# A change to a kernel

A Trainium2 kernel in Tile. Each change is traced through the code before it is run; then its result is given, and at the end why.

## The inputs

From the reference program:

~~~python
D_MODEL = 1024
BATCH = 1
SEQ = 256
DEPTH = 2
GRID_W = 64
CTX_LEN = 256
EPS = 1e-6
CONV_CH = 512
CONV_WIDTH = 31
N_HEADS = 8
HEAD_DIM = 64
V_DIM = 2 * HEAD_DIM
QK_W = N_HEADS * 2 * HEAD_DIM
ATTN_W = N_HEADS * V_DIM
Q_BLOCK = 128
ROPE_BASE = 10000.0
POOL_CH = 512
POOL_WINDOWS = (2, 4, 8, 16)
POOL_GROUP = POOL_CH // len(POOL_WINDOWS)
N_BRANCH = 3
D_FF = -(-(8 * D_MODEL) // (3 * 256)) * 256
N_MOD = 6
COL_A = 0
COL_Q = COL_A + 2 * CONV_CH
COL_K = COL_Q + QK_W
COL_V = COL_K + QK_W
COL_P = COL_V + ATTN_W
COL_G = COL_P + POOL_CH
IN_W = COL_G + N_BRANCH * D_MODEL
kernel_name = "hybrid_conv_diffattn_pool_dit_block"
_drawn_inputs = setup_inputs
def setup_inputs(seed: int = 0) -> dict:
    key = jax.random.key(seed)
    ks = jax.random.split(key, 32)
    f32 = jnp.float32
    nrm = lambda k, shape, s: jax.random.normal(k, shape, f32) * s
    gain = lambda k, shape: 1.0 + 0.02 * jax.random.normal(k, shape, f32)
    L = DEPTH
    return {
        "x": nrm(ks[0], (BATCH, SEQ, D_MODEL), 1.0),
        "c": nrm(ks[1], (BATCH, D_MODEL), 1.0),
        "ctx": nrm(ks[2], (BATCH, CTX_LEN, D_MODEL), 1.0),
        "c_ctx": nrm(ks[3], (D_MODEL,), 1.0),
        "w_mod": nrm(ks[4], (L, D_MODEL, N_MOD * D_MODEL), 0.5 * D_MODEL ** -0.5),
        "b_mod": nrm(ks[5], (L, N_MOD * D_MODEL), 0.02),
        "g_pre_mix": gain(ks[6], (L, D_MODEL)),
        "g_post_mix": gain(ks[7], (L, D_MODEL)),
        "w_in": nrm(ks[8], (L, D_MODEL, IN_W), D_MODEL ** -0.5),
        "b_gate": nrm(ks[9], (L, N_BRANCH * D_MODEL), 0.02),
        "conv_w": nrm(ks[10], (L, CONV_WIDTH, CONV_CH), CONV_WIDTH ** -0.5),
        "conv_b": nrm(ks[11], (L, CONV_CH), 0.02),
        "conv_ln_g": gain(ks[12], (L, CONV_CH)),
        "conv_ln_b": nrm(ks[13], (L, CONV_CH), 0.02),
        "w_conv_out": nrm(ks[14], (L, CONV_CH, D_MODEL), CONV_CH ** -0.5),
        "lam_q1": nrm(ks[15], (L, HEAD_DIM), 0.1),
        "lam_k1": nrm(ks[16], (L, HEAD_DIM), 0.1),
        "lam_q2": nrm(ks[17], (L, HEAD_DIM), 0.1),
        "lam_k2": nrm(ks[18], (L, HEAD_DIM), 0.1),
        "subln_g": gain(ks[19], (L, V_DIM)),
        "w_attn_out": nrm(ks[20], (L, ATTN_W, D_MODEL), ATTN_W ** -0.5),
        "w_pool_group": nrm(ks[21], (L, len(POOL_WINDOWS), POOL_GROUP, POOL_GROUP), POOL_GROUP ** -0.5),
        "pool_scale": 1.0 + 0.1 * jax.random.normal(ks[22], (L, POOL_CH), f32),
        "w_pool_out": nrm(ks[23], (L, POOL_CH, D_MODEL), POOL_CH ** -0.5),
        "w_out": nrm(ks[24], (L, D_MODEL, D_MODEL), D_MODEL ** -0.5),
        "g_pre_ffn": gain(ks[25], (L, D_MODEL)),
        "g_post_ffn": gain(ks[26], (L, D_MODEL)),
        "w_ffn_in": nrm(ks[27], (L, D_MODEL, 2 * D_FF), D_MODEL ** -0.5),
        "w_ffn_out": nrm(ks[28], (L, D_FF, D_MODEL), D_FF ** -0.5),
    }
def setup_inputs(seed=0):
    import zlib
    import numpy as np
    out = dict(_drawn_inputs(seed))
    spreads = {}
    factors = {'g_pre_mix': 5.967,
     'g_post_mix': 6.734,
     'b_gate': 8.0,
     'conv_b': 7.842,
     'conv_ln_g': 8.0,
     'conv_ln_b': 8.0,
     'lam_q1': 6.421,
     'lam_k1': 7.343,
     'lam_q2': 6.376,
     'lam_k2': 5.691,
     'subln_g': 8.0,
     'g_pre_ffn': 4.916,
     'g_post_ffn': 7.072}
    for name, (base, spread) in spreads.items():
        noise = np.random.default_rng([zlib.crc32(name.encode()), seed]).standard_normal(out[name].shape)
        drawn = base * np.exp(spread * noise) if base else spread * noise
        out[name] = __import__('jax').numpy.asarray(drawn.astype(out[name].dtype))
    for name, factor in factors.items():
        out[name] = (out[name] * factor).astype(out[name].dtype)
    return out
~~~

## The kernel

This version passes the check below. Parts that the changes do not touch are left out, as marked.

~~~python
import math
from collections import deque
from contextlib import ExitStack
import numpy as np
import concourse.bass as bass
import concourse.bacc as bacc
import concourse.tile as tile
from concourse import mybir
from concourse.bass_utils import run_bass_kernel_spmd
F32 = mybir.dt.float32
F32R = mybir.dt.float32r
AF = mybir.ActivationFunctionType
ALU = mybir.AluOpType
AX = mybir.AxisListType
PSUM = bass.MemoryType.PSUM
P = 128
D = 1024
KC = D // P
SEQ = 256
CTX = 256
NT = SEQ + CTX
DEPTH = 2
EPS = 1e-6
CONV_CH = 512
NCC = CONV_CH // P
CONV_W = 31
NH = 8
HD = 64
GRID_W = 64
# ... lines 30 to 38 left out
UW = 1024
O_BM = 0
O_GM = 48
O_GF = 56
O_BG = 64
O_CW = 88
O_CB = O_CW + NCC * CONV_W
O_LG = O_CB + 4
O_LB = O_LG + 4
O_SG = O_LB + 4
O_PS = O_SG + 1
NS = O_PS + 4
C_ID = 0
C_COS = 128
C_SIN = C_COS + SEQ
C_SEL = C_SIN + SEQ
C_OH = C_SEL + 2
C_ONE = C_OH + 63
C_EDGE = C_ONE + 1
NCONST = C_EDGE + 64
# ... lines 59 to 71 stand in the diff
        for name, gofs in (("po", 2 * D), ("co", 0)):
            for n in range(KC):
                order.append(("in", l, COL_G + gofs + n * P))
                if n % 2 == 0:
                    order.append((name, l, n // 2))
        for hf in range(2):
            order += [("wo", l, hf, kp) for kp in range(4)]
        for i in range(NFF):
            order += [("fi", l, i * P), ("fi", l, DFF + i * P)]
        for hf in range(2):
            order += [("fo", l, hf, kp) for kp in range(NFF // 2)]
    return order
def lay_unit(key, w):
    kind, l = key[0], key[1]
    if kind in ("in", "fi", "ao"):
        m = w[{"in": "w_in", "fi": "w_ffn_in", "ao": "w_attn_out"}[kind]][l]
        c = key[2] * P if kind == "ao" else key[2]
        return m[:, c:c + P].reshape(KC, P, P).transpose(1, 0, 2).reshape(P, UW)
    if kind in ("po", "co"):
        m = w[{"po": "w_pool_out", "co": "w_conv_out"}[kind]][l]
# ... lines 92 to 98 left out
    hf, kp = key[2], key[3]
# ... lines 100 to 107 left out
def lay_consts():
# ... lines 109 to 111 left out
    row = (tok // GRID_W).astype(np.float32)
    col = (tok % GRID_W).astype(np.float32)
    half = HD // 2
# ... lines 115 to 131 left out
def lay_params(w):
    prm = np.zeros((DEPTH, P, NS), np.float32)
# ... lines 134 to 143 left out
    prm[:, :, O_LG:O_LG + 4] = cm(w["conv_ln_g"], 4)
    prm[:, :, O_LB:O_LB + 4] = cm(w["conv_ln_b"], 4)
    prm[:, :, O_SG] = w["subln_g"]
    prm[:, :, O_PS:O_PS + 4] = cm(w["pool_scale"], 4)
    return prm
def lay_mod(w):
    m = w["w_mod"].reshape(DEPTH, 2, 4, P, 24, 256)
    return np.ascontiguousarray(m.transpose(0, 4, 1, 3, 2, 5)).reshape(
        DEPTH * 48, P, UW)
class Net:
    def __init__(self, ctx, tc, io):
        self.tc, self.nc, self.io = tc, tc.nc, io
        self.sb = ctx.enter_context(tc.tile_pool(name="sb", bufs=1))
        self.pp = ctx.enter_context(tc.tile_pool(name="pp", bufs=1, space=PSUM))
        self.dr = ctx.enter_context(tc.tile_pool(name="dr", bufs=1,
                                                 space=bass.MemoryType.DRAM))
        self.order = weight_order()
        self.prepped = deque()
        self.ui = 0
# ... lines 163 to 170 stand in the diff
        return self.sb.tile(shape, dt, tag=tag, name=f"{tag}{self.k}",
# ... lines 172 to 181 stand in the diff
    def prep(self):
        nc = self.nc
        key = self.order[self.pi]
        n = 512 if key[0] == "grp" else UW
        raw = self.t("raw", [P, UW])
        nc.sync.dma_start(out=raw[:, :n], in_=self.io["w"][self.pi, :, :n])
        hi = self.t("hi", [P, UW], F32R)
        lo = self.t("lo", [P, UW], F32R)
        nc.scalar.activation(hi[:, :n], raw[:, :n], AF.Copy)
        nc.vector.tensor_tensor(out=lo[:, :n], in0=raw[:, :n],
                                in1=hi[:, :n].bitcast(F32), op=ALU.subtract)
        self.prepped.append((key, hi, lo))
        self.pi += 1
    def unit(self, *key):
        while self.pi < len(self.order) and self.pi <= self.ui + self.AHEAD:
            self.prep()
        k, hi, lo = self.prepped.popleft()
        assert k == key, (k, key)
        self.ui += 1
        return hi, lo
    def step(self, n):
        while n > 0 and self.bg:
            self.bg.popleft()()
            n -= 1
    def drain(self):
        self.step(len(self.bg))
    def mm3(self, out, s, m, start, stop):
        (sh, sl), (mh, ml) = s, m
        mm = self.nc.tensor.matmul
        mm(out, sh, mh, start=start, stop=False)
        mm(out, sh, ml, start=False, stop=False)
        mm(out, sl, mh, start=False, stop=stop)
    def gemm_cm(self, out, u, acts, t0, t1, base=0):
        hi, lo = u
        n = len(acts)
        for k in range(n):
            c = slice((base + k) * P, (base + k + 1) * P)
            ah, al = acts[k]
            self.mm3(out, (hi[:, c], lo[:, c]), (ah[:, t0:t1], al[:, t0:t1]),
                     k == 0, k == n - 1)
    def split(self, hi, lo, src, lo_eng=None):
# ... lines 223 to 241 stand in the diff
            col = slice(part * 256, part * 256 + 256)
            for v in range(2 if l < DEPTH - 1 else 1):
                G = self.G[l, j, v]
                nc.tensor.matmul(ps[:, 256:512],
                                 self.sel[:, v:v + 1].to_broadcast([P, P]), rows,
                                 start=True, stop=True)
                rb = self.t("row", [P, 512])
                post = "g_post_mix" if j == 2 else "g_post_ffn"
                nc.sync.dma_start(
                    out=rb[:, 0:256],
                    in_=self.io["b_mod"][l:l + 1, j * D + col.start:j * D + col.stop]
                    .to_broadcast([P, 256]))
                nc.sync.dma_start(out=rb[:, 256:512],
                                  in_=self.io[post][l:l + 1, col].to_broadcast([P, 256]))
                nc.vector.tensor_tensor(out=G[:, col], in0=ps[:, 256:512],
                                        in1=rb[:, 0:256], op=ALU.add)
                nc.vector.tensor_tensor(out=G[:, col], in0=G[:, col], in1=rb[:, 256:512],
                                        op=ALU.mult)
            return
# ... lines 261 to 281 stand in the diff
            self.modv[l, j] = self.sb.tile([P, KC, 2], F32, tag=f"modv{j}",
                                           name=f"modv{l}_{j}", bufs=2)
    def new_G(self, l, j):
        for v in range(2 if l < DEPTH - 1 else 1):
            self.G[l, j, v] = self.t("G", [P, D])
    def load_params(self, l):
        nc = self.nc
        prm = self.sb.tile([P, NS], F32, tag="prm", name=f"prm{l}", bufs=2)
        nc.sync.dma_start(out=prm, in_=self.io["prm"][l])
        self.prm[l] = prm
    def rstd(self, ss, n, bias=None):
        r = self.st()
        self.nc.scalar.activation(r, ss, AF.Sqrt, scale=1.0 / n,
                                  bias=self.eps if bias is None else bias)
        self.nc.vector.reciprocal(out=r, in_=r)
        return r
    def stats(self, x, junk):
        nc = self.nc
        ss = self.st(2)
# ... lines 301 to 305 left out
    def affine_half(self, l, js, jc, H, tt, xs, i):
        nc = self.nc
        v = 0 if tt < 2 else 1
        S, sh = self.modv[l, jc], self.modv[l, js]
# ... lines 310 to 313 left out
        for c in range(4):
            kc = 4 * i + c
# ... lines 316 to 319 left out
            else:
                nc.scalar.activation(xs[i][:, sl], pt[:, sl], AF.Identity,
                                     scale=S[:, kc, v:v + 1], bias=sh[:, kc, v:v + 1])
        hi = H[0][i][:, :, tt * P:(tt + 1) * P]
        lo = H[1][i][:, :, tt * P:(tt + 1) * P]
        src = xs[i].rearrange("p (c t) -> p c t", c=4)
        self.split(hi, lo, src)
    def new_H(self):
        H = ([self.t("H", [P, 4, 512], F32R) for _ in range(2)],
             [self.t("H", [P, 4, 512], F32R) for _ in range(2)])
        acts = [(H[0][k // 4][:, k % 4, :], H[1][k // 4][:, k % 4, :])
                for k in range(KC)]
        return H, acts
    def norm_to_h(self, l, js, jc, H, tt, x, xs):
        nc = self.nc
        r = self.stats(x, xs)
        for i in range(2):
            nc.vector.tensor_scalar(xs[i], x[i], r, None, op0=ALU.mult)
        for i in range(2):
            self.affine_half(l, js, jc, H, tt, xs, i)
    def residual(self, l, jg, tt, y0, ss0, ps1, x, t1):
        nc = self.nc
        G = self.G[l, jg, 0 if tt < 2 else 1]
# ... lines 343 to 358 stand in the diff
        return y0, ss
    def out_proj(self, l, kind, nkp, acts, ntt, x, jg, tail, last):
        def mm(ps, u, kp, tt):
            hi, lo = u
            for kk in range(2):
                ah, al = acts[2 * kp + kk]
                c = slice(kk * 512, kk * 512 + 512)
                ts = slice(tt * P, (tt + 1) * P)
# ... lines 367 to 380 stand in the diff
            for tt in range(ntt):
                mm(pss[tt], u, kp, tt)
            self.step(1)
        us = [(kp, self.unit(kind, l, 1, kp)) for kp in range(nkp - last, nkp)]
        groups = [[tt] for tt in range(min(2, ntt))] + ([[2, 3]] if ntt > 2 else [])
        for grp in groups:
            for kp, u in us:
# ... lines 388 to 394 stand in the diff
    def rope_split(self, ps, scale, n):
        nc = self.nc
        q = self.c2("T")
        nc.scalar.activation(q[:, :n], ps[:, :n], AF.Copy, scale=scale)
        sh = self.t("sh", [P, SEQ])
        nc.vector.stream_shuffle(sh, q[:, 0:SEQ], [(i + 16) % 32 for i in range(32)])
        nc.vector.tensor_tensor(out=q[:, 0:SEQ], in0=q[:, 0:SEQ], in1=self.cos,
                                op=ALU.mult)
        nc.gpsimd.tensor_tensor(out=sh, in0=sh, in1=self.sin, op=ALU.mult)
        nc.vector.tensor_tensor(out=q[:, 0:SEQ], in0=q[:, 0:SEQ], in1=sh, op=ALU.add)
        hi, lo = self.c2("Q", F32R), self.c2("Q", F32R)
        self.split(hi[:, :n], lo[:, :n], q[:, :n])
        return hi, lo
    def lam_of(self, l):
        nc = self.nc
        lam_init = 0.8 - 0.6 * math.exp(-0.3 * l)
        lv = self.t("row", [P, 512])[:, 0:256]
        nc.sync.dma_start(out=lv, in_=self.io["lam"][l:l + 1, :].to_broadcast([P, 256]))
        v = lv.rearrange("p (a b d) -> p a b d", a=2, b=2)
        nc.vector.tensor_tensor(out=v[:, :, 0, :], in0=v[:, :, 0, :], in1=v[:, :, 1, :],
                                op=ALU.mult)
        s = self.st(2)
        nc.vector.tensor_reduce(out=s, in_=v[:, :, 0, :], axis=AX.X, op=ALU.add)
        nc.scalar.activation(s, s, AF.Exp)
        lam = self.sb.tile([P, 1], F32, tag="lam", name=f"lam{l}", bufs=2)
        nc.vector.tensor_tensor(out=lam, in0=s[:, 0:1], in1=s[:, 1:2], op=ALU.subtract)
        nc.vector.tensor_scalar(lam, lam, lam_init, None, op0=ALU.add)
        sg = self.sb.tile([P, 1], F32, tag="sg", name=f"sg{l}", bufs=2)
        nc.vector.tensor_scalar(sg, self.prm[l][:, O_SG:O_SG + 1], 1.0 - lam_init, None,
                                op0=ALU.mult)
# ... lines 425 to 431 stand in the diff
                ah, al = acts[2 * kp + kk]
                ts, c = slice(tt * P, (tt + 1) * P), slice(kk * 512, kk * 512 + 512)
                self.mm3(pss[tt], (ah[:, ts], al[:, ts]), (hi[:, c], lo[:, c]),
                         kp == 0 and kk == 0, kp == 3 and kk == 1)
        if first is not None:
            for kp in range(4):
                first(kp)
                u = self.unit("v", l, hf, kp)
                for tt in range(4):
                    mm(kp, u, tt)
        else:
            us = [self.unit("v", l, hf, kp) for kp in range(4)]
            for grp in ([0], [1], [2, 3]):
                for kp in range(4):
                    for tt in grp:
                        mm(kp, us[kp], tt)
        out = []
        for tt in range(4):
            hi, lo = self.c2("V", F32R), self.c2("V", F32R)
# ... lines 451 to 453 left out
    def scores(self, q, k, qt, k0, lam):
        nc = self.nc
        n = NT - k0
        es = []
        ss = self.st(2)
        mx = self.st(2)
        pss = [self.ps("s") for _ in range(2)]
        for a, b in ((0, 0), (0, 1), (1, 0)):
            for j in range(2):
                rp = slice(64 * j, 64 * j + 64)
                nc.tensor.matmul(pss[j][:, :n], q[a][rp, qt * P:(qt + 1) * P],
                                 k[b][rp, k0:NT], start=(a == 0 and b == 0),
                                 stop=(a == 1))
        for j in range(2):
            nc.vector.tensor_reduce(out=mx[:, j:j + 1], in_=pss[j][:, :n], axis=AX.X,
                                    op=ALU.max, negate=True)
            e = self.c2("E")
            nc.scalar.activation(e[:, :n], pss[j][:, :n], AF.Exp, bias=mx[:, j:j + 1],
                                 accum_out=ss[:, j:j + 1])
            es.append(e)
# ... lines 474 to 488 stand in the diff
            a = [self.scores(q, k, 2 * grp + i, k0, lam) for i in range(2)]
            nk = (NT - k0) // P
            for pr in range(nk // 2):
                pt = self.ps("t")
                for c in range(2):
                    for i in range(2):
                        nc.tensor.transpose(
                            pt[:, c * 256 + i * P:c * 256 + (i + 1) * P],
                            a[i][:, (2 * pr + c) * P:(2 * pr + c + 1) * P], self.ident)
                hi, lo = self.c2("A", F32R), self.c2("A", F32R)
                self.split(hi, lo, pt)
                for c in range(2):
                    kc = 2 * pr + c
                    vh, vl = V[k0 // P + kc]
                    s = slice(c * 256, c * 256 + 256)
# ... lines 504 to 521 stand in the diff
        for h in range(NH):
            bc = self.ps("t")
            nc.tensor.matmul(bc[:, :n], self.ident[0:NH, h:h + 1].to_broadcast([NH, P]),
                             rs[0:NH, :n], start=True, stop=True)
            nc.vector.scalar_tensor_tensor(out=os[h][:, :n], in0=os[h][:, :n], scalar=sg,
                                           in1=bc[:, :n], op0=ALU.mult, op1=ALU.mult)
            hi, lo = self.c2("V", F32R), self.c2("V", F32R)
# ... lines 529 to 534 stand in the diff
        n = nseq * SEQ
# ... lines 536 to 542 stand in the diff
                                        prm[:, O_CB + i:O_CB + i + 1], op0=ALU.mult,
                                        op1=ALU.add)
            return f
        def tap(i, d):
            def f():
                s = d - CONV_W // 2
                a, b = max(0, -s), min(SEQ, SEQ - s)
                w = O_CW + i * CONV_W + d
                av = accs[i][:, :n].rearrange("p (q t) -> p q t", q=nseq)[:, :, a:b]
                uv = us[i][:, :n].rearrange("p (q t) -> p q t", q=nseq)[:, :, a + s:b + s]
                nc.vector.scalar_tensor_tensor(out=av, in0=uv, scalar=prm[:, w:w + 1],
# ... lines 554 to 566 stand in the diff
            mu = total(accs)
            sq = []
# ... lines 569 to 582 stand in the diff
            for i in range(NCC):
                nc.vector.tensor_tensor(out=accs[i][:, :n], in0=accs[i][:, :n],
                                        in1=s2[:, :n], op=ALU.mult)
            for i in range(NCC):
                nc.scalar.activation(accs[i][:, :n], accs[i][:, :n], AF.Silu,
                                     scale=prm[:, O_LG + i:O_LG + i + 1],
                                     bias=prm[:, O_LB + i:O_LB + i + 1])
            for i in range(NCC):
                hi, lo = self.c2("E", F32R), self.c2("Q", F32R)
                self.split(hi[:, :n], lo[:, :n], accs[i][:, :n])
                out.append((hi[:, :n], lo[:, :n]))
        tasks = []
# ... lines 595 to 609 stand in the diff
            nc.gpsimd.memset(a[:, 8 + SEQ:W], 0.0)
            nc.scalar.activation(a[:, 8:8 + SEQ], p[:, s * SEQ:(s + 1) * SEQ], AF.Copy)
            src, n, d = a, W, 1
            for i in range(g + 1):
                dst = b0 if i % 2 == 0 else b1
                n -= d
                nc.gpsimd.tensor_tensor(out=dst[:, :n], in0=src[:, 0:n],
                                        in1=src[:, d:d + n], op=ALU.add)
                src, d = dst, d * 2
            o = 8 - w // 2
            sv = src[:, o:o + SEQ]
            ov = out[:, s * SEQ:(s + 1) * SEQ]
            nc.gpsimd.tensor_scalar(ov, sv, 1.0 / w, None, op0=ALU.mult)
            def edge(v):
                return bass.AP(v.tensor, v.offset, [v.ap[0], [SEQ - 8, 2], [1, 8]])
            nc.gpsimd.tensor_tensor(
                out=edge(ov), in0=edge(sv),
                in1=self.edges[:, g * 16:g * 16 + 16].rearrange("p (a b) -> p a b", a=2),
                op=ALU.mult)
            nc.gpsimd.tensor_tensor(out=ov, in0=ov, in1=a[:, 8:8 + SEQ], op=ALU.subtract)
        n = nseq * SEQ
        hi, lo = self.c2("E", F32R), self.c2("E", F32R)
        self.split(hi[:, :n], lo[:, :n], out[:, :n])
        return hi, lo
    def layer(self, l, H, acts, first, xin, xnext, tail):
        nc = self.nc
        need_ctx = l < DEPTH - 1
        nseq = 2 if need_ctx else 1
# ... lines 638 to 644 stand in the diff
        self.new_G(l, 2)
        fill = deque(range(8, 12))
        for h in range(NH):
            if h == 4:
                V1 = self.v_proj(l, 1, acts)
            qk = []
            for col, sc, m in ((COL_Q, HD ** -0.5, n), (COL_K, 1.0, NT)):
                u = self.unit("in", l, col + h * P)
# ... lines 653 to 700 stand in the diff
            else:
                m = ms[n_]
                nc.vector.tensor_tensor(out=gs[:, :n], in0=py[:, :n], in1=gs[:, :n],
                                        op=ALU.mult)
                nc.gpsimd.tensor_tensor(out=m[:, :n], in0=m[:, :n], in1=gs[:, :n],
                                        op=ALU.add)
            if branch == 0:
                hi, lo = self.c2("V", F32R), self.c2("V", F32R)
                self.split(hi[:, :n], lo[:, :n], m[:, :n])
                mhl.append((hi[:, :n], lo[:, :n]))
        for n_ in range(KC):
            merge(1, n_, yb, ("ao", l, n_), 0)
            self.step(6)
        hi, lo = self.unit("grp", l)
        yc = []
        for g in range(4):
            ps = self.ps("g")
            c = slice(g * P, (g + 1) * P)
# ... lines 719 to 721 left out
            nc.scalar.activation(z[:, :n], ps[:, :n], AF.Copy,
                                 scale=prm[:, O_PS + g:O_PS + g + 1])
# ... lines 724 to 726 left out
        for n_ in range(KC):
# ... lines 728 to 730 left out
        self.drain()
        x = self.load_x(xin, ntt, "Q")
        self.new_modv_fill(l)
        for n_ in range(KC):
# ... lines 735 to 738 left out
            if n_ >= 4 and self.fill:
                self.fill.popleft()()
        while self.fill:
            self.fill.popleft()()
        H2, acts2 = self.new_H()
        xs_d = self.dr.tile([ntt, P, D], F32, name=f"xs{l}_0", tag=f"xs{l}_0")
# ... lines 745 to 748 left out
        self.out_proj(l, "wo", 4, mhl, ntt, x, 2, mid, 4 if need_ctx else 2)
        tags = ["V"] * 16 + ["O"] * 8 + ["Q"] * 8 + ["E"] * 6 + ["A"] * 6
        self.new_G(l, 5)
        fill = deque((l, b) for b in range(20, 24))
        if l + 1 < DEPTH:
            self.load_params(l + 1)
            self.new_modv(l + 1)
            for part in range(4):
                fill.append((l + 1, part))
# ... lines 758 to 764 stand in the diff
            hi, lo = self.c2(tags[2 * i], F32R), self.c2(tags[2 * i + 1], F32R)
            self.split(hi[:, :n], lo[:, :n], s[:, :n])
            fa.append((hi[:, :n], lo[:, :n]))
        i0 = 0
# ... lines 769 to 775 stand in the diff
                        self.gemm_cm(pss[i][j][:, t0:t0 + SEQ], us[i][j], acts2, t0,
                                     t0 + SEQ)
            for i in range(2):
# ... lines 779 to 785 stand in the diff
            if fill:
                self.mod_block(*fill.popleft())
        while fill:
            self.mod_block(*fill.popleft())
        x = self.load_x(xs_d, ntt, "V")
        self.out_proj(l, "fo", NFF // 2, fa, ntt, x, 5, tail, 4 if need_ctx else 2)
    def new_modv_fill(self, l):
        self.fill = deque()
        for part in range(4):
            for j in (3, 4):
                self.fill.append(lambda b=j * 4 + part: self.mod_block(l, b))
    def load_x(self, src, ntt, tag):
        x = []
        for tt in range(ntt):
            xt = [self.c2(tag), self.c2(tag)]
            for i in range(2):
                self.nc.sync.dma_start(out=xt[i], in_=src[tt, :, i * 512:(i + 1) * 512])
            x.append(xt)
        return x
    def run(self):
        nc, io = self.nc, self.io
        self.prm, self.modv, self.G = {}, {}, {}
# ... lines 808 to 811 left out
        self.ident = const[:, C_ID:C_ID + P]
        self.cos = const[:, C_COS:C_COS + SEQ]
        self.sin = const[:, C_SIN:C_SIN + SEQ]
        self.sel = const[:, C_SEL:C_SEL + 2]
        self.onehot = const[:, C_OH:C_OH + 63]
        self.edges = const[:, C_EDGE:C_EDGE + 64]
        self.ones512 = const[:, C_ONE:C_ONE + 1].to_broadcast([P, P])
        self.eps = self.sb.tile([P, 1], F32, tag="eps", name="eps")
        nc.vector.memset(self.eps, EPS)
        self.cc = self.sb.tile([P, KC, 32], F32, tag="cc", name="cc")
        nc.vector.memset(self.cc, 0.0)
        for v in range(2):
            nc.scalar.activation(self.cc[:, :, v], cvec[:, v, :], AF.Silu)
        self.load_params(0)
        self.new_modv(0)
        x = self.load_x(io["x"], 4, "V")
        H, acts = self.new_H()
        for tt in range(4):
            junk = (self.c2("T"), self.c2("T"))
# ... lines 831 to 839 stand in the diff
                for tt in range(4):
                    nc.tensor.transpose(pt[:, tt * P:(tt + 1) * P], x[tt][i][:, cs],
                                        self.ident)
                h = self.c2("T")
                S, sh = self.modv[0, 1], self.modv[0, 0]
                nc.vector.tensor_scalar(h[:, 0:SEQ], pt[:, 0:SEQ], S[:, c, 0:1],
                                        sh[:, c, 0:1], op0=ALU.mult, op1=ALU.add)
                nc.scalar.activation(h[:, SEQ:NT], pt[:, SEQ:NT], AF.Identity,
                                     scale=S[:, c, 1:2], bias=sh[:, c, 1:2])
                self.split(acts[c][0], acts[c][1], h)
        xin = io["x"]
        for l in range(DEPTH):
            if l + 1 < DEPTH:
                xnext = self.dr.tile([4, P, D], F32, name=f"xs{l}_1", tag=f"xs{l}_1")
                Hn, actsn = self.new_H_later()
                def tail(tt, xt, tmp, xnext=xnext, l=l):
                    if self.Hn is None:
                        self.Hn, acts_ = self.new_H()
                        self.actsn.extend(acts_)
# ... lines 859 to 863 left out
            else:
                xnext = None
                def tail(tt, xt, tmp):
                    for i in range(2):
                        nc.sync.dma_start(
                            out=io["out"][tt, :, i * 512:(i + 1) * 512], in_=xt[i])
            self.layer(l, H, acts, first if l == 0 else None, xin, xnext, tail)
            if xnext is not None:
                xin, H, acts = xnext, self.Hn, self.actsn
    def new_H_later(self):
        self.Hn, self.actsn = None, []
        return self.Hn, self.actsn
def build(shapes):
    nc = bacc.Bacc("TRN2", target_bir_lowering=False, num_devices=1)
# ... lines 878 to 884 stand in the diff
    "w": (len(weight_order()), P, UW),
    "wmod": (DEPTH * 48, P, UW),
    "prm": (DEPTH, P, NS),
    "const": (P, NCONST),
    "cvec": (P, 2, KC),
    "x": (4, P, D),
    "b_mod": (DEPTH, 6 * D),
    "g_post_mix": (DEPTH, D),
    "g_post_ffn": (DEPTH, D),
    "lam": (DEPTH, 4 * HD),
}
def lay_inputs(w):
    order = weight_order()
    units = np.empty((len(order), P, UW), np.float32)
    for i, key in enumerate(order):
        units[i] = lay_unit(key, w)
    cv = np.stack([w["c"][0], w["c_ctx"]]).reshape(2, KC, P).transpose(2, 0, 1)
    return {
# ... lines 903 to 911 left out
        "lam": np.concatenate([w["lam_q1"], w["lam_k1"], w["lam_q2"], w["lam_k2"]],
                              axis=1),
# ... lines 914 to 920 left out
~~~

## The check

Each version is built for the chip and then run in the instruction-level simulator with its race detector on. The run must end, and the outputs must be finite and agree with the reference within bounds. A version can fail by a data race, a semaphore race, a deadlock, NaN or inf, wrong values, a read of memory that it has not written, or a refusal by the build. The simulator fills memory that was never written with NaN and refuses most reads of bytes that still belong to an earlier tile. Tile gives a tile its slot at its first write; tiles of one tag take their slots in the order in which the code first writes them, while other ready work may be reordered; a deadlock over slots is found when the kernel is built.

## Change 1, to the kernel above

~~~diff
--- before.py
+++ after.py
@@ -59,13 +59,18 @@
 def weight_order():
     order = []
     for l in range(DEPTH):
+        glu = []
+        for i in range(NCC):
+            glu += [("in", l, i * P), ("in", l, CONV_CH + i * P)]
+        if l == DEPTH - 1:
+            order += glu
         for hf in range(2):
             order += [("v", l, hf, kp) for kp in range(4)]
             for h in range(4 * hf, 4 * hf + 4):
                 order += [("in", l, COL_Q + h * P), ("in", l, COL_K + h * P)]
-        for i in range(NCC):
-            order += [("in", l, i * P), ("in", l, CONV_CH + i * P)]
         order += [("in", l, COL_P + g * P) for g in range(4)]
+        if l < DEPTH - 1:
+            order += glu
         for n in range(KC):
             order += [("in", l, COL_G + D + n * P), ("ao", l, n)]
         order += [("grp", l)]
@@ -163,8 +168,9 @@
         self.pi = 0
         self.bg = deque()
         self.k = 0
+        self.half = {}
     BUFS = {"raw": 3, "hi": 4, "lo": 4, "mod": 2, "H": 4, "V": 16, "O": 8, "Q": 8,
-            "E": 6, "A": 6, "T": 6, "G": 2, "row": 2, "rows": 2, "st": 24, "sh": 2,
+            "E": 6, "A": 6, "T": 4, "S": 2, "G": 2, "row": 2, "rows": 2, "st": 24, "sh": 2,
             "modv": 2}
     def t(self, tag, shape, dt=F32):
         self.k += 1
@@ -172,10 +178,18 @@
                             bufs=self.BUFS[tag])
     def c2(self, tag, dt=F32, n=512):
         return self.t(tag, [P, 512], dt)[:, 0:n]
+    def cn(self, tag, n):
+        if n == 512:
+            return self.c2(tag)
+        if self.half.get(tag) is None:
+            self.half[tag] = self.c2(tag)
+            return self.half[tag][:, 0:256]
+        t, self.half[tag] = self.half[tag], None
+        return t[:, 256:512]
     def ps(self, tag):
         self.k += 1
         return self.pp.tile([P, 512], F32, tag="ps" + tag, name=f"ps{tag}{self.k}",
-                            bufs={"g": 4, "s": 2, "t": 2}[tag])
+                            bufs={"g": 3, "s": 2, "t": 2, "o": 1}[tag])
     def st(self, n=1):
         return self.t("st", [P, 8])[:, 0:n]
     AHEAD = 3
@@ -223,19 +237,32 @@
         self.nc.scalar.activation(hi, src, AF.Copy)
         (lo_eng or self.nc.vector).tensor_tensor(out=lo, in0=src, in1=hi.bitcast(F32),
                                                  op=ALU.subtract)
-    def mod_block(self, l, b, bias_rows=None):
+    def mod_load(self, l, b, tag=None):
+        raws = []
+        src = self.io["wmod"]
+        for kh in range(2):
+            if tag is None:
+                raw = self.t("mod", [P, UW])
+                self.nc.sync.dma_start(out=raw, in_=src[l * 48 + b * 2 + kh])
+                raws += [raw[:, kk * 256:(kk + 1) * 256] for kk in range(4)]
+            else:
+                for i in range(2):
+                    raw = self.c2(tag.popleft())
+                    self.nc.sync.dma_start(
+                        out=raw, in_=src[l * 48 + b * 2 + kh, :, i * 512:(i + 1) * 512])
+                    raws += [raw[:, 0:256], raw[:, 256:512]]
+        return raws
+    def mod_block(self, l, b, raws=None):
         nc = self.nc
         j, part = b // 4, b % 4
+        if raws is None:
+            raws = self.mod_load(l, b)
         ps = self.ps("t")
-        for kh in range(2):
-            raw = self.t("mod", [P, UW])
-            nc.sync.dma_start(out=raw, in_=self.io["wmod"][l * 48 + b * 2 + kh])
-            for kk in range(4):
-                nc.tensor.matmul(ps[32 * kk:32 * kk + 32, 0:256],
-                                 self.cc[:, 4 * kh + kk, :],
-                                 raw[:, kk * 256:(kk + 1) * 256],
-                                 start=(kh == 0), stop=(kh == 1),
-                                 tile_position=(0, 32 * kk), skip_group_check=True)
+        for k in range(KC):
+            kk = k % 4
+            nc.tensor.matmul(ps[32 * kk:32 * kk + 32, 0:256], self.cc[:, k, :], raws[k],
+                             start=(k < 4), stop=(k >= 4),
+                             tile_position=(0, 32 * kk), skip_group_check=True)
         rows = self.t("rows", [P, 256])
         nc.scalar.activation(rows, ps[:, 0:256], AF.Copy)
         if j in (2, 5):
@@ -261,21 +288,20 @@
         dst = self.modv[l, j]
         prm = self.prm[l]
         for c in range(2):
-            kc = 2 * part + c
-            nc.tensor.matmul(ps[:, 256 + 2 * c:258 + 2 * c], rows[:, c * P:(c + 1) * P],
-                             self.sel, start=True, stop=True)
-        for c in range(2):
-            kc = 2 * part + c
-            src = ps[:, 256 + 2 * c:258 + 2 * c]
-            bm = prm[:, O_BM + j * 8 + kc:O_BM + j * 8 + kc + 1]
-            if j in (0, 3):
-                nc.vector.tensor_scalar(dst[:, kc, :], src, bm, None, op0=ALU.add)
-            else:
-                g = O_GM if j == 1 else O_GF
-                nc.vector.tensor_scalar(dst[:, kc, :], src, bm, 1.0, op0=ALU.add,
-                                        op1=ALU.add)
-                nc.vector.tensor_scalar(dst[:, kc, :], dst[:, kc, :],
-                                        prm[:, g + kc:g + kc + 1], None, op0=ALU.mult)
+            nc.tensor.transpose(ps[:, 256 + c * P:256 + (c + 1) * P],
+                                rows[:, c * P:(c + 1) * P], self.ident)
+        kc = slice(2 * part, 2 * part + 2)
+        d = dst[:, kc, :]
+        nc.vector.tensor_reduce(
+            out=d, in_=ps[:, 256:512].rearrange("p (c j v) -> p c v j", c=2, j=4)[:, :, 0:2],
+            axis=AX.X, op=ALU.add)
+        def col(o):
+            return prm[:, o + 2 * part:o + 2 * part + 2].unsqueeze(2).to_broadcast([P, 2, 2])
+        nc.vector.tensor_tensor(out=d, in0=d, in1=col(O_BM + j * 8), op=ALU.add)
+        if j in (1, 4):
+            nc.vector.scalar_tensor_tensor(out=d, in0=d, scalar=1.0,
+                                           in1=col(O_GM if j == 1 else O_GF),
+                                           op0=ALU.add, op1=ALU.mult)
     def new_modv(self, l):
         for j in (0, 1, 3, 4):
             self.k += 1
@@ -343,16 +369,15 @@
         ss1 = self.st()
         nc.scalar.activation(t1, ps1, AF.Square, accum_out=ss1)
         r = self.rstd(ss1, D, bias=ss0)
-        nc.vector.scalar_tensor_tensor(out=t1, in0=ps1, scalar=r, in1=G[:, 512:1024],
-                                       op0=ALU.mult, op1=ALU.mult)
-        nc.vector.scalar_tensor_tensor(out=y0, in0=y0, scalar=r, in1=G[:, 0:512],
-                                       op0=ALU.mult, op1=ALU.mult)
-        nc.vector.tensor_tensor(out=x[0], in0=x[0], in1=y0, op=ALU.add)
-        nc.vector.tensor_tensor(out=x[1], in0=x[1], in1=t1, op=ALU.add)
-    def evict_y0(self, ps):
+        nc.vector.tensor_tensor(out=t1, in0=ps1, in1=G[:, 512:1024], op=ALU.mult)
+        nc.vector.scalar_tensor_tensor(out=x[1], in0=t1, scalar=r, in1=x[1],
+                                       op0=ALU.mult, op1=ALU.add)
+        nc.vector.scalar_tensor_tensor(out=x[0], in0=y0, scalar=r, in1=x[0],
+                                       op0=ALU.mult, op1=ALU.add)
+    def evict_y0(self, ps, G):
         nc = self.nc
         y0 = self.c2("T")
-        nc.scalar.activation(y0, ps, AF.Copy)
+        nc.vector.tensor_tensor(out=y0, in0=ps, in1=G[:, 0:512], op=ALU.mult)
         ss = self.st()
         nc.scalar.activation(ps, ps, AF.Square, accum_out=ss)
         nc.vector.tensor_scalar(ss, ss, 1.0 / D, EPS, op0=ALU.mult, op1=ALU.add)
@@ -367,14 +392,14 @@
                 self.mm3(ps, (ah[:, ts], al[:, ts]), (hi[:, c], lo[:, c]),
                          kp == 0 and kk == 0, kp == nkp - 1 and kk == 1)
         y = {}
-        pss = [self.ps("g") for _ in range(ntt)]
+        pss = [self.ps("gggo"[tt]) for tt in range(ntt)]
         for kp in range(nkp):
             u = self.unit(kind, l, 0, kp)
             for tt in range(ntt):
                 mm(pss[tt], u, kp, tt)
             self.step(1)
         for tt in range(ntt):
-            y[tt] = self.evict_y0(pss[tt])
+            y[tt] = self.evict_y0(pss[tt], self.G[l, jg, 0 if tt < 2 else 1])
         pss = [self.ps("s" if tt < 2 else "g") for tt in range(ntt)]
         for kp in range(nkp - last):
             u = self.unit(kind, l, 1, kp)
@@ -388,7 +413,7 @@
                 for tt in grp:
                     mm(pss[tt], u, kp, tt)
             for tt in grp:
-                t1 = self.c2("T")
+                t1 = self.c2("S")
                 y0, ss0 = y[tt]
                 self.residual(l, jg, tt, y0, ss0, pss[tt], x[tt], t1)
                 tail(tt, x[tt], (y0, t1))
@@ -425,7 +450,7 @@
         return lam, sg
     def v_proj(self, l, hf, acts, first=None):
         nc = self.nc
-        pss = [self.ps("g") for _ in range(4)]
+        pss = [self.ps(t) for t in ("gggo" if first is not None else "ggss")]
         def mm(kp, u, tt):
             hi, lo = u
             for kk in range(2):
@@ -474,15 +499,14 @@
         r = self.st(2)
         nc.vector.reciprocal(out=r, in_=ss)
         nc.vector.tensor_tensor(out=r[:, 1:2], in0=r[:, 1:2], in1=lam, op=ALU.mult)
-        nc.gpsimd.tensor_scalar(es[1][:, :n], es[1][:, :n], r[:, 1:2], None,
-                                op0=ALU.mult)
+        nc.scalar.activation(es[1][:, :n], es[1][:, :n], AF.Copy, scale=r[:, 1:2])
         nc.vector.scalar_tensor_tensor(out=es[0][:, :n], in0=es[0][:, :n],
                                        scalar=r[:, 0:1], in1=es[1][:, :n],
                                        op0=ALU.mult, op1=ALU.subtract)
         return es[0]
     def head(self, l, h, q, k, V, lam, need_ctx):
         nc = self.nc
-        po = self.ps("t")
+        po = self.ps("o")
         hc = slice((h % 4) * P, (h % 4) * P + P)
         for grp in range(2 if need_ctx else 1):
             k0 = 0 if grp == 0 else SEQ
@@ -504,18 +528,18 @@
                     self.mm3(po[:, grp * 256:grp * 256 + 256], (vh[:, hc], vl[:, hc]),
                              (hi[:, s], lo[:, s]), kc == 0, kc == nk - 1)
         n = NT if need_ctx else SEQ
-        o = self.c2("O")
+        o = self.cn("O", n)
         nc.scalar.activation(o[:, :n], po[:, :n], AF.Copy)
         return o
     def subln(self, os, sg, n):
         nc = self.nc
-        ssq = self.ps("t")
+        ssq = self.ps("o")
         for h in range(NH):
-            sq = self.c2("T")
+            sq = self.c2("row")
             nc.scalar.activation(sq[:, :n], os[h][:, :n], AF.Square)
             nc.tensor.matmul(ssq[0:32, :n], self.onehot[:, 31 - h:63 - h], sq[:, :n],
                              start=(h == 0), stop=(h == NH - 1))
-        rs = self.c2("T")
+        rs = self.c2("row")
         nc.scalar.activation(rs[0:NH, :n], ssq[0:NH, :n], AF.Sqrt, bias=self.eps[0:NH])
         nc.vector.reciprocal(out=rs[0:NH, :n], in_=rs[0:NH, :n])
         acts = []
@@ -529,6 +553,22 @@
             self.split(hi[:, :n], lo[:, :n], os[h][:, :n])
             acts.append((hi[:, :n], lo[:, :n]))
         return acts
+    def glu(self, l, acts, n, after_first):
+        nc = self.nc
+        us = []
+        for i in range(NCC):
+            pa, pg = self.ps("g"), self.ps("g")
+            self.gemm_cm(pa[:, :n], self.unit("in", l, i * P), acts, 0, n)
+            self.gemm_cm(pg[:, :n], self.unit("in", l, CONV_CH + i * P), acts, 0, n)
+            sgm = self.c2("S")
+            nc.scalar.activation(sgm[:, :n], pg[:, :n], AF.Sigmoid)
+            u = self.cn("Q" if n == NT else "O", n)
+            nc.vector.tensor_tensor(out=u[:, :n], in0=pa[:, :n], in1=sgm[:, :n],
+                                    op=ALU.mult)
+            us.append(u)
+            if i == 0 and after_first is not None:
+                after_first()
+        return us
     def conv_tasks(self, l, us, nseq, out):
         nc = self.nc
         prm = self.prm[l]
@@ -536,7 +576,7 @@
         accs = []
         def first(i):
             def f():
-                acc = self.c2("Q")
+                acc = self.cn("Q" if nseq == 2 else "O", n)
                 accs.append(acc)
                 w = O_CW + i * CONV_W + CONV_W // 2
                 nc.vector.tensor_scalar(acc[:, :n], us[i][:, :n], prm[:, w:w + 1],
@@ -554,13 +594,13 @@
                                                in1=av, op0=ALU.mult, op1=ALU.add)
             return f
         def total(src):
-            t = self.c2("T")
+            t = self.c2("row")
             nc.gpsimd.tensor_tensor(out=t[:, :n], in0=src[0][:, :n], in1=src[1][:, :n],
                                     op=ALU.add)
             for i in range(2, NCC):
                 nc.gpsimd.tensor_tensor(out=t[:, :n], in0=t[:, :n], in1=src[i][:, :n],
                                         op=ALU.add)
-            ps = self.ps("t")
+            ps = self.ps("o")
             nc.tensor.matmul(ps[:, :n], self.ones512, t[:, :n], start=True, stop=True)
             return ps
         def norm():
@@ -569,14 +609,14 @@
             for i in range(NCC):
                 nc.vector.tensor_tensor(out=accs[i][:, :n], in0=accs[i][:, :n],
                                         in1=mu[:, :n], op=ALU.subtract)
-            t = self.c2("T")
-            s2 = self.c2("T")
+            t = self.c2("row")
+            s2 = self.c2("row")
             nc.scalar.activation(t[:, :n], accs[0][:, :n], AF.Square)
             for i in range(1, NCC):
                 nc.scalar.activation(s2[:, :n], accs[i][:, :n], AF.Square)
                 nc.gpsimd.tensor_tensor(out=t[:, :n], in0=t[:, :n], in1=s2[:, :n],
                                         op=ALU.add)
-            var = self.ps("t")
+            var = self.ps("o")
             nc.tensor.matmul(var[:, :n], self.ones512, t[:, :n], start=True, stop=True)
             nc.scalar.activation(s2[:, :n], var[:, :n], AF.Sqrt, bias=self.eps)
             nc.vector.reciprocal(out=s2[:, :n], in_=s2[:, :n])
@@ -595,15 +635,14 @@
         for i in range(NCC):
             tasks.append(first(i))
             tasks += [tap(i, d) for d in range(CONV_W) if d != CONV_W // 2]
-        tasks.append(norm)
-        return tasks
+        return tasks, norm
     def pool_group(self, l, g, p, nseq):
         nc = self.nc
         w = WINDOWS[g]
-        out = self.c2("T")
+        out = self.c2("E")
         W = SEQ + 16
         for s in range(nseq):
-            a = self.c2("A")[:, :W]
+            a = self.c2("V")[:, :W]
             b0 = self.c2("A")[:, :W]
             b1 = self.c2("A")[:, :W] if g > 0 else None
             nc.gpsimd.memset(a[:, 0:8], 0.0)
@@ -638,7 +677,13 @@
         n = nseq * SEQ
         ntt = 2 * nseq
         prm = self.prm[l]
-        os = []
+        os, yb, ya = [], [], []
+        def os_to_yb():
+            yb.extend(self.subln(os, sg, n))
+        if not need_ctx:
+            us = self.glu(l, acts, n, None)
+            taps, norm = self.conv_tasks(l, us, nseq, ya)
+            self.bg.extend(taps)
         V = self.v_proj(l, 0, acts, first)
         lam, sg = self.lam_of(l)
         pend = None
@@ -653,48 +698,43 @@
                 ps = self.ps("g")
                 self.gemm_cm(ps[:, :m], u, acts, 0, m)
                 qk.append(self.rope_split(ps, sc, m))
+                self.step(8)
             if pend is not None:
                 os.append(self.head(l, *pend, lam, need_ctx))
             pend = (h, qk[0], qk[1], V if h < 4 else V1)
             if h % 2 == 0 and fill:
                 self.mod_block(l, fill.popleft())
         os.append(self.head(l, *pend, lam, need_ctx))
-        us = []
-        for i in range(NCC):
-            pa, pg = self.ps("g"), self.ps("g")
-            self.gemm_cm(pa[:, :n], self.unit("in", l, i * P), acts, 0, n)
-            self.gemm_cm(pg[:, :n], self.unit("in", l, CONV_CH + i * P), acts, 0, n)
-            sgm = self.c2("T")
-            nc.scalar.activation(sgm[:, :n], pg[:, :n], AF.Sigmoid)
-            u = self.c2("Q")
-            nc.vector.tensor_tensor(out=u[:, :n], in0=pa[:, :n], in1=sgm[:, :n],
-                                    op=ALU.mult)
-            us.append(u)
-            if i == 0:
-                yb = self.subln(os, sg, n)
-        ya = []
-        self.bg.extend(self.conv_tasks(l, us, nseq, ya))
         pooled = []
         for g in range(4):
             ps = self.ps("g")
             self.gemm_cm(ps[:, :n], self.unit("in", l, COL_P + g * P), acts, 0, n)
             pooled.append(self.pool_group(l, g, ps, nseq))
             self.step(6)
+        if need_ctx:
+            us = self.glu(l, acts, n, lambda: os_to_yb())
+            taps, norm = self.conv_tasks(l, us, nseq, ya)
+            self.bg.extend(taps + [norm])
+        else:
+            self.drain()
+            os_to_yb()
+            self.bg.append(norm)
         ms = []
         mhl = []
         def merge(branch, n_, yact, u_y, base):
-            pg, py = self.ps("g"), self.ps("g")
+            t = "gs"[n_ % 2]
+            pg, py = self.ps(t), self.ps(t)
             u = self.unit("in", l, COL_G + branch * D + n_ * P)
             self.gemm_cm(pg[:, :n], u, acts, 0, n)
             u_y = self.unit(*u_y) if u_y is not None else self.last_u
             self.last_u = u_y
             self.gemm_cm(py[:, :n], u_y, yact, 0, n, base)
-            gs = self.c2("T")
+            gs = self.c2("S")
             nc.scalar.activation(gs[:, :n], pg[:, :n], AF.Sigmoid,
                                  bias=prm[:, O_BG + branch * 8 + n_:
                                           O_BG + branch * 8 + n_ + 1])
             if branch == 1:
-                m = self.c2("O")
+                m = self.cn("O", n)
                 nc.vector.tensor_tensor(out=m[:, :n], in0=py[:, :n], in1=gs[:, :n],
                                         op=ALU.mult)
                 ms.append(m)
@@ -758,7 +798,7 @@
                 fill.append((l + 1, 4 + part))
         fa = []
         def pair(i, pu, pg):
-            s = self.c2("T")
+            s = self.c2("S")
             nc.scalar.activation(s[:, :n], pu[:, :n], AF.Silu)
             nc.vector.tensor_tensor(out=s[:, :n], in0=pg[:, :n], in1=s[:, :n],
                                     op=ALU.mult)
@@ -769,7 +809,7 @@
         if need_ctx:
             us = [(self.unit("fi", l, i * P), self.unit("fi", l, DFF + i * P))
                   for i in range(2)]
-            pss = [(self.ps("g"), self.ps("g")) for _ in range(2)]
+            pss = [(self.ps(t), self.ps(t)) for t in "gs"]
             for t0 in (0, SEQ):
                 for i in range(2):
                     for j in range(2):
@@ -779,7 +819,8 @@
                 pair(i, *pss[i])
             i0 = 2
         for i in range(i0, NFF):
-            pu, pg = self.ps("g"), self.ps("g")
+            t = "gs"[i % 2]
+            pu, pg = self.ps(t), self.ps(t)
             self.gemm_cm(pu[:, :n], self.unit("fi", l, i * P), acts2, 0, n)
             self.gemm_cm(pg[:, :n], self.unit("fi", l, DFF + i * P), acts2, 0, n)
             pair(i, pu, pg)
@@ -831,9 +872,15 @@
             r = self.stats(x[tt], junk)
             for i in range(2):
                 nc.vector.tensor_scalar(x[tt][i], x[tt][i], r, None, op0=ALU.mult)
+        loads = {}
+        tags = {0: "Q", 1: "O", 2: "AAAAAAEE", 3: "EEEEVVVV"}
+        for kp in range(4):
+            for j in (0, 1):
+                loads[kp, j] = self.mod_load(0, 4 * j + kp, deque((tags[kp] * 8)[4 * j:]))
+            self.prep()
         def first(kp):
             for j in (0, 1):
-                self.mod_block(0, 4 * j + kp)
+                self.mod_block(0, 4 * j + kp, loads[kp, j])
             for c in (2 * kp, 2 * kp + 1):
                 pt = self.ps("t")
                 i, cs = c // 4, slice((c % 4) * P, (c % 4 + 1) * P)
@@ -878,7 +925,7 @@
     io = {n: nc.dram_tensor(n, s, F32, kind="ExternalInput").ap()
           for n, s in shapes.items()}
     io["out"] = nc.dram_tensor("out", (2, P, D), F32, kind="ExternalOutput").ap()
-    with tile.TileContext(nc) as tc, ExitStack() as ctx:
+    with tile.TileContext(nc, schedule_with_timeline_sim=True) as tc, ExitStack() as ctx:
         Net(ctx, tc, io).run()
     return nc
 SHAPES = {
~~~

### Trace

1. Hunks in order.
   - `weight_order`: the glu units go first in layer 1 and after the pool units in layer 0.
   - `BUFS`: T 6→4, new S 2. `cn` hands out 256-column halves.
   - PSUM: g 3, s 2, t 2, o 1.
   - `mod_load`/`mod_block`: preloaded rows, transposes and a reduce instead of selector matmuls.
   - `residual`/`evict_y0`: G is multiplied in at eviction.
   - `out_proj`: banks "gggo"; t1 in S.
   - `v_proj`: "gggo" or "ggss".
   - `scores`: one scale moves to the scalar engine. `head`: bank o.
   - `subln`, `total`, `norm`: scratch in row, bank o.
   - `glu` and `conv_tasks`: new order, whole Q tiles or O halves.
   - `pool_group`: `out` T→E, `a` A→V.
   - `layer`: pool groups now precede glu and subln.
   - `merge`/`pair`: banks alternate g and s; scratch in S.
   - `run`: loads into Q, O, A, E, V. `build`: timeline scheduling.

2. Unit order. In layer 0 the calls are v/q/k, pool, glu, merge, matching `order += glu` after the COL_P units. In layer 1 glu runs first, then v. The assert `k == key` holds in both. The four early `self.prep()` calls set pi = 4, and `unit` with ui = 0 adds none, since 4 <= 3 is false.

3. PSUM sums to 3+2+2+1 = 8 banks of 2 KiB, which is the Trainium skill's count. `"gggo"[tt]` takes three g and one o. The second half takes two s and two g after the evictions. `merge` takes two banks of one tag. No request needs more than its tag holds at once.

4. `mod_block` arithmetic. `cc` is zero outside columns 0 and 1 of 32, so each 32-row strip kk holds two useful rows. After the transpose, column 32*kk+v is that partial sum; `"p (c j v) -> p c v j"` with j=4 and v=32 cut to 0:2 sums the four. ps columns 256:512 are written by two transposes before the reduce. The values match the old selector form, whose selector rows are unprinted.

5. Residual algebra: the old form was y*r*G + x; the new one has y0 = ps*G, then y0*r + x. The square still reads unmultiplied `ps`. Equal within rounding.

6. Startup slots. kp 0 takes 8 Q and kp 1 takes 8 O; kp 2 takes 6 A and 2 E; kp 3 takes 4 E and 4 V beside the 8 V of `load_x`, 12 of 16. All are freed by the four `first` calls, which precede the V writes of `v_proj`.

7. O in layer 1: us 4 halves, accs 4, heads 8, which is 16 halves or 8 tiles, filling 8 slots. `ms` needs 4 more tiles; the two us tiles are free after `self.drain()`, and norm runs at the first `self.step(6)`. That closes.

8. E inside `pool_group`, layer 0. Is 6 enough with `out = self.c2("E")` added? Writes per group are out, hi, lo. `pooled` keeps hi and lo until the grp gemm, which comes after the whole merge(1) loop; the gemm's own lines are left out, but no printed line between reads `pooled`.
   - g=0: out0, hi0, lo0; out0 is freed after the split. Live: 2.
   - g=1: out1, hi1, lo1 bring it to 5; out1 is freed. Live: 4.
   - g=2: out2 makes 5, hi2 makes 6, lo2 would be the 7th.
   
   `split` computes lo from `in0=src`, which is out2, so out2 cannot be released first. lo2 must await hi0 or lo0, hence the grp gemm for g=0. out3 queues behind lo2 in the same tag.

9. An over-full E alone need not be fatal: the old code also kept 8 hi/lo tiles against 6 slots, yet merge(1) did not depend on them, so the grp gemm could run and release them. Does anything needed by merge(1) now depend on group 3? The V tag answers this. Group 3 with nseq = 2 writes `a = self.c2("V")` twice. Each begins with `nc.gpsimd.memset(a[:, 0:8], 0.0)`, which takes a slot without needing out3. Each is last read by `in1=a[:, 8:8 + SEQ], op=ALU.subtract` on `ov`, a view of out3. With out3 unplaced, both stay live.

10. Subln now runs later, through `us = self.glu(l, acts, n, lambda: os_to_yb())`, and writes hi, lo in V for each of 8 heads: 16 tiles, all 16 slots. Code order places them after group 3's two V tiles, so they cannot overtake those. After V and V1 retire there are 14 slots; heads 0 to 6 take them, and head 7's hi and lo wait for group 3's `a`.

11. `merge(1, 0, yb, ...)` runs `gemm_cm` over all 8 entries of `yact`, including yb[7]. It stops there with ao unit 0 held. The grp unit stands 16 units after the first merge unit in an in-order tag of 4 hi and 4 lo slots, so it is not prepared until merges complete. Its matmul for g=0 therefore cannot run.

12. The cycle: lo2 and out3 (E) wait for hi0/lo0; those wait for the grp gemm; that waits for the grp unit's hi/lo slots; those wait for merge(1); that waits for yb[7]; its V slots wait for group 3's `a`; and that waits for out3. Could reordering break it? Same-tag first writes keep code order, and no slot frees from outside: the earlier E holders are the scores tiles, already transposed, and the V holders are read by the heads. The conv taps use Q only.

13. Remaining places. `row` has at most two live tiles in `norm` (t, s2), and every other use is contiguous. T holds four y0, S one or two. The scalar-engine scale with a `[P,1]` operand is legal by the Trainium skill's account of ACTIVATE. No gpsimd instruction in the diff gains a PSUM operand.

14. Weighing: the arithmetic, banks and units hold. The slot cycle in layer 0 follows from counts alone on every schedule (E 7 against 6, V 18 against 16 while group 3 is held) and is met when slots are assigned at build time. The forecast is a deadlock over slots, before any value is computed.

Verdict before the run: it deadlocks (chance of passing: 5 in 100).

### Result

The version deadlocked.

~~~text
DeadlockException: Deadlock detected!
Tile E662_2732 (needed by I-2734, InstTensorTensor from kernel.py::238) is waiting for a slot of tag 'E' of pool 'sb' (bufs=6); all of that tag's slots are held by E635_2613, E636_2614, E648_2671, E649_2672, E654_2706, E661_2731.
Tile V718_2943 (needed by I-2945, InstActivation from kernel.py::237) is waiting for a slot of tag 'V' of pool 'sb' (bufs=16); all of that tag's slots are held by V668_2767, V671_2780, V697_2894, V698_2895, V700_2901, V701_2902, V703_2908, V704_2909, V706_2915, V707_2916, V709_2922, V710_2923, V712_2929, V713_2930, V715_2936, V716_2937.
Tile S779_3352 (needed by I-3353, InstActivation from kernel.py::733) is waiting for a slot of tag 'S' of pool 'sb' (bufs=2); all of that tag's slots are held by S758_3207, S769_3280.
Tile hi777_3324 (needed by I-3326, InstActivation from kernel.py::204) is waiting for a slot of tag 'hi' of pool 'sb' (bufs=4); all of that tag's slots are held by hi743_3083, hi753_3149, hi764_3222, hi774_3294.
Tile pss782_3363 (needed by I-3400, InstMatmult from kernel.py::225) is waiting for a slot of tag 'pss' of pool 'pp' (bufs=2); all of that tag's slots are held by pss762_3219, pss781_3362.
Tile raw793_3436 (needed by I-3437, InstDMACopy from kernel.py::201) is waiting for a slot of tag 'raw' of pool 'sb' (bufs=3); all of that tag's slots are held by raw776_3322, raw783_3364, raw786_3394.
Tile row1178_5782 (needed by I-5783, InstDMACopy from kernel.py::277) is waiting for a slot of tag 'row' of pool 'sb' (bufs=2); all of that tag's slots are held by row1161_5686, row1162_5692.
Tile mod1174_5766 (needed by I-5767, InstDMACopy from kernel.py::246) is waiting for a slot of tag 'mod' of pool 'sb' (bufs=2); all of that tag's slots are held by mod1157_5670, mod1158_5672.
If the tiles on a line above must be live at the same time, raise bufs= for their tag or give some of them another tag.
  line 965, in kernel: nc = build(SHAPES)
[cut]
~~~

## Trying a fix

Steps 8 to 12 of the trace hold. E662_2732 is lo2, stuck behind six E tiles; V668_2767 and V671_2780 are group 3's `a` tiles, so V718_2943, head 7's hi, waits. The repair returns `out` to T, idle here, and keeps every other retagging.

~~~diff
--- before.py
+++ after.py
@@ -640,5 +640,5 @@
         nc = self.nc
         w = WINDOWS[g]
-        out = self.c2("E")
+        out = self.c2("T")
         W = SEQ + 16
         for s in range(nseq):
~~~

Groups 0 to 2 fill E with exactly six hi/lo tiles. Group 3 finishes `ov` in one of four T slots, frees both V tiles, and only its hi/lo wait for the grp gemm. In layer 1 the early `norm` queues four more E tiles behind them, which merge(1) does not read. The main risk is the tags in the unprinted lines after the grp gemm, which could clash with those held E tiles. Chance of passing: 80 in 100.

The patched version passed the check.

The run confirms that `out = self.c2("T")` removes the deadlock, and that the unprinted lines after the grp product, left open as a risk, do not clash with the held E tiles; nothing was run on a chip. The patch cures the fault for the check. It gives up one retagging, and group 3's `out` keeps one of four T slots until the grp products begin. The other hunks passed only together.

## Why change 1 failed

The rule, from the code and the message, is that a slot is freed only after its tile's last use, and that first writes of one tag keep code order. Before the change `out` was T, `a` was A and `subln` preceded pooling, so a smaller E shortage, of group 3's `hi` and `lo`, waited harmlessly for grp. With the patch that smaller shortage is back, and it holds no V tile.

On a chip. The build stops while the instructions are being ordered, so no program exists and nothing reaches a chip.

The trace in hindsight. The forecast was right. Steps 8 to 12 decided it, and they hold: the holders in the message match their counts. Step 1's line that pool groups precede glu holds for layer 0 alone; in layer 1 glu runs first, as step 2 says. Step 7 does close, but not through norm: norm's E tiles queue behind those in `pooled`, so the accs outlast merge(1), and the head tiles that `subln` releases make up the rest. Step 8 leaned on the left-out lines of the grp product, which it stated. The `row` and `mod` waits are likely downstream of the cycle. The patched version supports the trace's account of the arithmetic, banks and unit order, as it keeps them all and passes.

To carry over. When a change moves a scratch tile to another tag, cuts the slots of a tag or delays a consumer, list which tiles of that tag outlive the call and follow each waiting first write through the in-order tags until it reaches a release or returns to itself. A shortage that was harmless can become a cycle when a second tag is held by the waiting work.
